# A change to a kernel

A Trainium2 kernel in raw Bass. Each change is traced through the code before it is run; then its result is given, and at the end why.

## The inputs

From the reference program:

~~~python
D_MODEL = 1024
BATCH = 1
SEQ = 512
DEPTH = 1
D_MIX = D_MODEL
CONV_CH = D_MIX // 2
CONV_WIDTH = 31
FOX_HEADS = 8
FOX_HEAD_DIM = 64
FOX_WIDTH = FOX_HEADS * FOX_HEAD_DIM
Q_BLOCK = 128
N_MEM = 256
MEM_HEADS = 4
MEM_HEAD_DIM = 128
MEM_INNER = MEM_HEADS * MEM_HEAD_DIM
D_FF = 4 * D_MODEL
EPS = 1e-6
NEG_INF = -1e30
IN_COLS = 2 * CONV_CH + 3 * FOX_WIDTH + FOX_HEADS
DEPTH_2 = 2
CHUNK = 64
N_EVEN = (DEPTH_2 + 1) // 2
N_ODD = DEPTH_2 // 2
RMS_EPS = 1e-6
DIFF_HEADS = 4
DIFF_HEAD_DIM = 64
DIFF_V_DIM = 2 * DIFF_HEAD_DIM
DIFF_WIDTH = DIFF_HEADS * DIFF_V_DIM
POOL_WINDOWS = (2, 4, 8, 16)
POOL_GROUPS = len(POOL_WINDOWS)
POOL_WIDTH = D_MODEL // 2
POOL_GROUP_DIM = POOL_WIDTH // POOL_GROUPS
AB_IN_WIDTH = 3 * DIFF_WIDTH + POOL_WIDTH
AB_OUT_IN = DIFF_WIDTH + POOL_WIDTH
GLA_HEADS = 4
GLA_KEY_DIM = D_MODEL // 2
GLA_VAL_DIM = D_MODEL
GLA_HK = GLA_KEY_DIM // GLA_HEADS
GLA_HV = GLA_VAL_DIM // GLA_HEADS
GLA_GATE_RANK = 16
GLA_GATE_TEMP = 16.0
def setup_inputs(seed=0):
    out = dict(first_inputs(seed))
    for name, value in second_inputs(seed + 1).items():
        if name != "x":
            out[name + "_2"] = value
    return out
def setup_inputs(seed=0):
    import zlib
    import numpy as np
    out = dict(_drawn_inputs(seed))
    spreads = {}
    factors = {'conv_ln_b': 3.274,
     'norm_mix_2': 3.688,
     'norm_ffn_2': 3.549,
     'norm_final_2': 2.826,
     'ab_lambda_2': 8.0,
     'ab_subln_2': 8.0,
     'gla_b_gk_2': 2.965,
     'gla_norm_2': 8.0}
    for name, (base, spread) in spreads.items():
        noise = np.random.default_rng([zlib.crc32(name.encode()), seed]).standard_normal(out[name].shape)
        drawn = base * np.exp(spread * noise) if base else spread * noise
        out[name] = jnp.asarray(drawn.astype(out[name].dtype))
    for name, factor in factors.items():
        out[name] = (out[name] * factor).astype(out[name].dtype)
    return out
~~~

## The kernel

This version passes the check below. Parts that the changes do not touch are left out, as marked.

~~~python
import itertools
from contextlib import ExitStack
import concourse.bass as bass
from concourse import mybir
P = 128
D = 1024
KT = D // P
S = 512
TT = S // P
NMEM = 256
EPS = 1e-6
F32 = mybir.dt.float32
F32R = mybir.dt.float32r
BF16 = mybir.dt.bfloat16
U8 = mybir.dt.uint8
ALU = mybir.AluOpType
ACT = mybir.ActivationFunctionType
AX = mybir.AxisListType
VEC_LAYOUT = [("mix_pre", 8), ("mix_post", 8), ("mem_pre", 8), ("mem_post", 8), ("memkv", 8),
# ... lines 20 to 26 stand in the diff
    VEC[_n] = _at
    _at += _c
NVEC = _at
CONV_W = 31
PAD = CONV_W - 1
UW = S + PAD
NQ = 73
# ... lines 34 to 37 left out
def each(stages, kind, n):
    return [(f"{p}_{kind}", n) for p in stages]
# ... lines 40 to 46 left out
DIF_T, DIF_O, DIF_F = 4, (5, 6), 7
U_BANKS = (7, 6, 7, 7)
U_READ = {2: 0, 3: 1, 5: 2, 8: 3}
U_DOUBLE = 3
CK_BANKS = (5, 0, 1, 2)
Z_BANKS = (3, 4, 6, 7)
E_BANKS = (5, 2)
# ... lines 54 to 59 stand in the diff
LN_STAT = (6, 8)
LN_XC = 6
LN_SQ = 6
LN_RSQRT = 8
LN_NORM = 8
LN_GATE = 9
ACT_SCALED = 6
FAMILIES = {
# ... lines 68 to 86 left out
    "pv": [("fox_pv", 16), ("mem_pv", 16), ("dif_pv", 16)],
    "high": [("mem_high", 4), ("sub_high", 4), ("gla_high", 8)],
    "low": [("u_low", 4), ("mem_low", 4), ("sub_low", 4), ("gla_low", 8)],
    "read": [("m1_ga_read", 8), ("m1_q_read", 4), ("m1_k_read", 4), ("m1_mk_read", 2),
             ("m2_q_read", 4), ("b_bq_read", 4), ("b_bk_read", 4), ("c_cq_read", 4),
             ("c_ck_read", 4), ("c_cg_read", 8)],
    "quad": [("ga_quad", 3), ("v_quad", 3), ("mv_quad", 1), ("out_quad", 3), ("mq_quad", 3), ("m3_quad", 3),
# ... lines 94 to 102 stand in the diff
    "ln1": [("sg_ln1", 4), ("ff_ln1", 1), ("su_ln1", 4), ("cz_ln1", 4), ("cs_ln1", 8)],
    "elem": [("sg_arg", 4), ("ln_xc", 4), ("ln_norm", 4), ("dif_ocopy", 4),
             ("cz_log", 4), ("cs_arg", 8)],
    "gate": [("sg_done", 4), ("su_done", 4), ("cs_done", 8)],
}
for _kind in ("ln", "rb"):
    FAMILIES[_kind] = [("m1_" + _kind, 1), ("mm_" + _kind, 2)] + each(
# ... lines 110 to 123 left out
def build(nc, xT, memT, wstream, vecs, w_f, w_gk, gk_up, pool_w, bands, ident_d, masks_bf, gla_masks, out):
    ctx = ExitStack()
    with ctx:
        def sb(name, shape, dt=F32):
            return ctx.enter_context(nc.sbuf_tensor(name, shape, dt))
        sems = {}
        def sem(name):
            name = SHARED[name][0] if name in SHARED else name
            if name not in sems:
                sems[name] = ctx.enter_context(nc.semaphore(name))
            return sems[name]
        def nth(name, n):
            return n + SHARED[name][1] if name in SHARED else n
        X = sb("X", [P, KT, S])
        AH = sb("AH", [P, KT, S], F32R)
        AL = sb("AL", [P, KT, S], F32R)
        HH = sb("HH", [P, KT, S], F32R)
        HL = sb("HL", [P, KT, S], F32R)
        RAW = sb("RAW", [P, 4, 1024])
        WH = sb("WH", [P, 4, KT, P], F32R)
        WL = sb("WL", [P, 4, KT, P], F32R)
        Y = sb("Y", [P, KT, S])
        MIX = sb("MIX", [P, 20, S])
        TMP = sb("TMP", [P, 8, S])
        RB = sb("RB", [P, S])
        IDENT = sb("IDENT", [P, P])
        ONES = sb("ONES", [P, P])
# ... lines 151 to 157 stand in the diff
        VC = sb("VC", [P, NVEC])
        ST = sb("ST", [P, 16])
        MAXI = sb("MAXI", [P, 8])
        SUMI = sb("SUMI", [P, 8])
        RC = sb("RC", [P, 4])
        B = [ctx.enter_context(nc.psum_tensor(f"bank{i}", [P, S], F32)) for i in range(8)]
        Yf = Y[:].rearrange("p t n -> p (t n)")
        SUM = TMP[:, 6, :]
        def vec(name, i=0, n=1, parts=P):
            return VC[0:parts, VEC[name] + i:VEC[name] + i + n]
        def f32(ap):
            return ap.bitcast(F32)
# ... lines 170 to 180 left out
        def _(sp):
            sp.dma_start(RAW[:, 0, 0:S], wstream[0, 0, 0][:, 0:S]).then_inc(sem("raw_half"), 16)
            sp.dma_start(X[:, 0, :], xT[:, 0, :]).then_inc(sem("x_first"), 16)
            sp.dma_start(RAW[:, 0, S:2 * S], wstream[0, 0, 0][:, S:2 * S]).then_inc(sem("raw_first0"), 16)
            sp.dma_start(X[:, 1, :], xT[:, 1, :]).then_inc(sem("x_in0"), 16)
            for u in range(1, 4):
                sp.dma_start(RAW[:, u, :], wstream[0, u // 2, u % 2]).then_inc(sem(f"raw_first{u}"), 16)
                sp.dma_start(X[:, 2 * u:2 * u + 2, :], xT[:, 2 * u:2 * u + 2, :]).then_inc(sem(f"x_in{u}"), 16)
# ... lines 189 to 198 left out
        def _(pool):
# ... lines 200 to 203 left out
            def split(i, first):
                for s in range(4):
# ... lines 206 to 218 left out
                    nc.gpsimd.tensor_tensor(
                        WL[:, s, :, :].rearrange("p k n -> p (k n)"), RAW[:, s, :],
                        f32(WH[:, s, :, :].rearrange("p k n -> p (k n)")), ALU.subtract
# ... lines 222 to 224 left out
            for half, (landed, high, ready) in enumerate([("raw_half", "w_half", "half_split"), ("raw_first0", "w_high", "raw_split0")]):
# ... lines 226 to 231 left out
                nc.gpsimd.tensor_tensor(wl, raw, f32(wh), ALU.subtract).then_inc(sem(ready), 1)
# ... lines 233 to 239 left out
        MK = MIX[:, 16:18, :].rearrange("p t (h n) -> p (t h) n", n=NMEM)
# ... lines 241 to 269 left out
        def _(pe):
# ... lines 271 to 344 left out
            def stat(p, cols=False, bank=7):
                pe.wait_ge(sem(f"{p}_sum"), nth(f"{p}_sum", 7 if p in POST_SQ else 6))
                mm(B[bank][:], ONES[:], SUM, start=True, stop=True).then_inc(sem(f"{p}_stat"), 1)
                if cols:
                    for t in range(TT):
                        last = mm(B[6][:, t:t + 1], SUM[:, t * P:(t + 1) * P], ONES[:, 0:1],
                                  start=True, stop=True)
                    last.then_inc(sem(f"{p}_statc"), 1)
            def post_stat(p):
                pe.wait_ge(sem(f"{p}_ysum"), nth(f"{p}_ysum", 7))
                mm(B[7][:], ONES[:], SUM, start=True, stop=False)
                pe.wait_ge(sem(f"{p}_ysq"), nth(f"{p}_ysq", 8))
                mm(B[7][:], ONES[:], TMP[:, 5, :], start=False, stop=True).then_inc(sem(f"{p}_ystat"), 1)
            def attention(p, scores, values, o_place, ready=None):
# ... lines 359 to 361 left out
                for i in range(n_steps + LAG + 1):
# ... lines 363 to 382 left out
                    if 0 <= j < n_steps:
                        h, qt, kl = a["steps"][j]
                        tile = j // a["per_tile"]
                        if j % a["per_tile"] == 0 and tile >= 2:
                            pe.wait_ge(sem(a["ofree"]), nth(a["ofree"], tile - 1))
                        pe.wait_ge(sem(f"{p}_tcopy"), nth(f"{p}_tcopy", j + 1))
                        o = o_place(h, qt, B[a["ob"][tile % 2]])
                        for kb in range(kl // P):
# ... lines 391 to 412 stand in the diff
                    pe.wait_ge(sem("mm_sum"), nth("mm_sum", 5))
                elif j >= 2:
                    pe.wait_ge(sem("m1_q_read"), nth("m1_q_read", j - 1))
                unit(B[1 + j][:], a_high, a_low, n=U0["k"] + j)
            pe.wait_ge(sem("m1_q_read"), nth("m1_q_read", 3))
            mm(B[5][:, 0:NMEM], ONES[:], TMP[:, 4, 0:NMEM], start=True, stop=True).then_inc(sem("mm_stat"), 1)
            for t in range(2):
                last = mm(B[5][:, NMEM + t:NMEM + t + 1], TMP[:, 4, t * P:(t + 1) * P], ONES[:, 0:1],
                          start=True, stop=True)
            last.then_inc(sem("mm_stat"), 1)
# ... lines 423 to 428 left out
            def mem_projections():
                for j in range(4):
# ... lines 431 to 435 left out
                    o = B[3][:, (j % 2) * NMEM:(j % 2 + 1) * NMEM]
# ... lines 437 to 469 left out
            def out_first():
# ... lines 471 to 473 left out
                for k in range(4):
# ... lines 475 to 477 left out
                    for j in range(3):
                        wh = WH[:, k // 2, 4 * (k % 2) + j, :]
                        wl = WL[:, k // 2, 4 * (k % 2) + j, :]
                        mm(B[OUT_BANKS[j]][:], wh, AH[:, k, :], start=(k == 0), stop=False)
                        mm(B[OUT_BANKS[j]][:], wh, AL[:, k, :], start=False, stop=False)
                        mm(B[OUT_BANKS[j]][:], wl, AH[:, k, :], start=False, stop=False)
# ... lines 484 to 504 left out
            for i in range(len(fox) + 3):
# ... lines 506 to 525 left out
                if i == LN_STAT[0]:
                    pe.wait_ge(sem("ln_sum"), nth("ln_sum", 1))
                    mm(B[7][:], ONES[:], TMP[:, 3, :], start=True, stop=True).then_inc(sem("ln_stat"), 1)
                if i == LN_STAT[1]:
                    pe.wait_ge(sem("ln_sum"), nth("ln_sum", 2))
                    mm(B[7][:], ONES[:], TMP[:, 3, :], start=True, stop=True).then_inc(sem("ln_stat"), 1)
# ... lines 532 to 588 left out
            for j in range(4):
                s = j
                pe.wait_ge(sem(f"raw_split{s}"), nth(f"raw_split{s}", U0["mo"] // 4 + 1))
                for half in range(2):
# ... lines 593 to 602 left out
                    last.then_inc(sem("mo_half" if half == 0 else "unit_done"), 1)
# ... lines 604 to 610 left out
            def fin_stat(half):
                pe.wait_ge(sem("tail_sum"), nth("tail_sum", half + 1))
                mm(B[TAIL_STAT[half]][:, HALVES[half]], ONES[:], SUM[:, HALVES[half]], start=True, stop=True).then_inc(sem("tail_stat"), 1)
# ... lines 614 to 668 left out
            pe.wait_ge(sem("lam_prod"), nth("lam_prod", 1))
            pe.wait_ge(sem("b_rc"), nth("b_rc", 1))
            mm(B[6][:, 0:2], ONES[0:64, :], ST[0:64, 8:10], start=True, stop=True).then_inc(sem("lam_sum"), 1)
# ... lines 672 to 709 left out
                    pe.wait_ge(sem("pool_r"), nth("pool_r", g + 1))
# ... lines 711 to 775 left out
            pe.wait_ge(sem("c_wgk"), nth("c_wgk", 1))
# ... lines 777 to 949 left out
        def _(act):
# ... lines 951 to 954 left out
                nc.scalar.activation(buf, src, ACT.Ln, scale=1.0 / n, bias=vec("eps")).then_inc(sem(f"{p}_ln"), 1)
# ... lines 956 to 973 left out
                nc.scalar.activation(RC[:, 0:n], B[bank][:, 0:n], ACT.Ln, scale=1.0 / D, bias=vec("eps")).then_inc(sem(f"{p}_lnc"), 1)
# ... lines 975 to 1025 left out
                nc.scalar.activation(AH[:, t, :], X[:, t, :], ACT.Copy, scale=vec("mix_pre", t)).then_inc(sem("m1_ah"), 1)
                if t >= 2:
                    act.wait_ge(sem("m1_al"), nth("m1_al", t - 1))
                nc.scalar.activation(B[4 + t % 2][:], X[:, t, :], ACT.Copy, scale=vec("mix_pre", t)).then_inc(sem("m1_xg"), 1)
# ... lines 1030 to 1037 left out
            act.wait_ge(sem("gk_clear"), nth("gk_clear", 1))
            for g in range(4):
                act.dma_start(GT[32 * g:32 * g + 16, 1, :], gk_up).then_inc(sem("gkup_in"), 16)
# ... lines 1041 to 1044 left out
                act.wait_ge(sem("m1_ga_read"), nth("m1_ga_read", j + 1 if j < 2 else j + 3))
# ... lines 1046 to 1064 left out
                    act.wait_ge(sem("m1_ga_read"), nth("m1_ga_read", 8))
                elif t == 2:
                    act.wait_ge(sem("m1_f_z"), nth("m1_f_z", 1))
# ... lines 1068 to 1070 left out
            act.wait_ge(sem("m1_f_z"), nth("m1_f_z", 2))
# ... lines 1072 to 1082 left out
            act.wait_ge(sem("mm_stat"), nth("mm_stat", 2))
            nc.scalar.activation(TMP[:, 4, NMEM:S], B[5][:, 0:NMEM], ACT.Ln, scale=1.0 / D, bias=vec("eps")).then_inc(sem("mm_ln"), 1)
            nc.scalar.activation(ST[:, 0:2], B[5][:, NMEM:NMEM + 2], ACT.Ln, scale=1.0 / D, bias=vec("eps")).then_inc(sem("mm_ln"), 1)
# ... lines 1086 to 1168 left out
                  else act.wait_ge(sem("mo_half"), nth("mo_half", t // 2 + 1)), lambda t: B[t % 4])
# ... lines 1170 to 1205 left out
            act.wait_ge(sem("lam_sum"), nth("lam_sum", 1))
# ... lines 1207 to 1213 left out
            def pool_out(g):
# ... lines 1215 to 1217 left out
                nc.scalar.activation(Y[:, 6, :], B[DIF_F][:], ACT.Copy, scale=vec("pool_scale", g)).then_inc(sem("pool_hi"), 1)
# ... lines 1219 to 1223 left out
            def head_rsqrt(h):
                o = B[DIF_O[h % 2]][:]
                act.wait_ge(sem("sub_stat"), nth("sub_stat", h + 1))
                nc.scalar.activation(o, o, ACT.Ln, scale=1.0 / P, bias=vec("eps")).then_inc(sem("sub_ln"), 1)
# ... lines 1228 to 1315 left out
            def gate(j):
# ... lines 1317 to 1319 left out
                nc.scalar.activation(GT[:, j % 2, :], GT[:, j % 2, :], ACT.Exp).then_inc(sem("cs_done"), 1)
# ... lines 1321 to 1329 left out
            for h in range(4):
# ... lines 1331 to 1336 left out
                nc.scalar.activation(GT[:, 2, :], B[3][:], ACT.Square).then_inc(sem("gla_osq"), 1)
                nc.scalar.activation(GT[:, 3, :], B[4][:], ACT.Square).then_inc(sem("gla_osq"), 1)
                act.wait_ge(sem("gla_ostat"), nth("gla_ostat", h + 1))
                nc.scalar.activation(B[5][:], B[5][:], ACT.Ln, scale=1.0 / 256, bias=vec("eps")).then_inc(sem("gla_oln"), 1)
# ... lines 1341 to 1350 left out
            for t in range(KT - 2):
                act.wait_ge(sem("f1_x"), nth("f1_x", t + 1))
                nc.scalar.activation(Y[:, t, :], X[:, t, :], ACT.Square).then_inc(sem("fin_xsq"), 1)
            def tail_square(n):
                t, c = KT - 2 + n % 2, HALVES[n // 2]
                act.wait_ge(sem("tail_x"), nth("tail_x", n + 1))
                nc.scalar.activation(Y[:, t, c], X[:, t, c], ACT.Square).then_inc(sem("tail_sq"), 1)
            def tail_rsqrt(half):
                o = B[TAIL_STAT[half]][:, HALVES[half]]
                act.wait_ge(sem("tail_stat"), nth("tail_stat", half + 1))
                nc.scalar.activation(o, o, ACT.Ln, scale=1.0 / D, bias=vec("eps")).then_inc(sem("tail_ln"), 1)
# ... lines 1362 to 1370 left out
        def _(dve):
            v = nc.vector
            count = {}
            def done(ins, name):
                count[name] = count.get(name, 0) + 1
                return count[name]
            def own(ins, name):
                dve.wait_ge(sem(name), nth(name, done(ins, name)))
            def low(p, t, gain):
                dve.wait_ge(sem(f"{p}_ah"), nth(f"{p}_ah", t + 1))
                done(v.scalar_tensor_tensor(out=AL[:, t, :], in0=X[:, t, :], scalar=vec(gain, t),
                                            in1=f32(AH[:, t, :]), op0=ALU.mult, op1=ALU.subtract).then_inc(sem(f"{p}_al"), 1), f"{p}_al")
            def square_sum(p, t):
                if t == 3:
                    dve.wait_ge(sem(f"{p}_xsq"), nth(f"{p}_xsq", 4))
                    own(v.tensor_tensor(Y[:, 0:2, :], Y[:, 0:2, :], Y[:, 2:4, :], ALU.add).then_inc(sem(f"{p}_sum"), 1), f"{p}_sum")
                    done(v.tensor_tensor(SUM, Y[:, 0, :], Y[:, 1, :], ALU.add).then_inc(sem(f"{p}_sum"), 1), f"{p}_sum")
                elif t > 3:
                    dve.wait_ge(sem(f"{p}_xsq"), nth(f"{p}_xsq", t + 1))
                    dve.wait_ge(sem(f"{p}_sum"), nth(f"{p}_sum", t - 2))
                    own(v.tensor_tensor(SUM, SUM, Y[:, t, :], ALU.add).then_inc(sem(f"{p}_sum"), 1), f"{p}_sum")
            def read_rows(first, j, bank, name, dst, scale=1.0, rb=RB[:], in_quad=None):
# ... lines 1393 to 1396 left out
                if scale == 1.0:
                    ins = v.tensor_tensor(dst, bank, rb, ALU.mult)
                else:
                    ins = v.scalar_tensor_tensor(out=dst, in0=bank, scalar=scale, in1=rb, op0=ALU.mult, op1=ALU.mult)
                return done(ins.then_inc(sem(name), 1), name)
            def maxima(p, i):
# ... lines 1403 to 1405 left out
                for s in range(a["subs"]):
# ... lines 1407 to 1410 left out
                    done(v.tensor_reduce(MAXI[:, n % 8:n % 8 + 1], B[a["sbanks"][(i % rot) * a["subs"] + s]][:, 0:kl],
                                         AX.X, ALU.max, negate=True).then_inc(sem(f"{p}_max"), 1), f"{p}_max")
            def probabilities(p, i):
# ... lines 1414 to 1418 left out
                own(v.reciprocal(SUMI[:, n % 8:n % 8 + subs], SUMI[:, n % 8:n % 8 + subs]).then_inc(sem("dve_step"), 1), "dve_step")
# ... lines 1420 to 1422 left out
                else:
                    p1 = TMP[:, (i % 3) * subs + 1, 0:kl]
                    own(v.tensor_scalar(p1, p1, SUMI[:, n % 8 + 1:n % 8 + 2], ST[:, 12:13], ALU.mult, ALU.mult).then_inc(sem(f"{p}_recip"), 1), f"{p}_recip")
                    done(v.scalar_tensor_tensor(out=p0, in0=p0, scalar=SUMI[:, n % 8:n % 8 + 1], in1=p1,
                                                op0=ALU.mult, op1=ALU.subtract).then_inc(sem(f"{p}_probs"), 1), f"{p}_probs")
# ... lines 1428 to 1434 left out
                    if each:
                        each(i)
            def split_out(p, m, base):
                dve.wait_ge(sem(f"{p}_high"), nth(f"{p}_high", m + 1))
                done(v.tensor_tensor(HL[:, base + m, :], B[ATT[p]["ob"][m % 2]][:], f32(HH[:, base + m, :]),
                                     ALU.subtract).then_inc(sem(f"{p}_low"), 1), f"{p}_low")
            def sigmoid_arg(dst, src, buf):
# ... lines 1442 to 1448 stand in the diff
                own(v.tensor_tensor(SUM, SUM, B[POST_SQ["m1"][t % 2]][:], ALU.add).then_inc(sem("m1_sum"), 1), "m1_sum")
            for t in range(KT):
                dve.wait_ge(sem("m1_xg"), nth("m1_xg", t + 1))
                done(v.tensor_tensor(AL[:, t, :], B[4 + t % 2][:], f32(AH[:, t, :]), ALU.subtract).then_inc(sem("m1_al"), 1), "m1_al")
                if t >= 2:
# ... lines 1454 to 1461 stand in the diff
                for c in range(0, 4, 2):
                    for j in range(CONV_W):
                        for cc in (c, c + 1):
                            w = vec("conv_w", cc * CONV_W + j)
                            acc = B[6 + cc % 2][:]
                            if count.get("conv", 0) >= 2:
                                dve.wait_ge(sem("conv"), nth("conv", count["conv"] - 1))
                            if j == 0:
                                ins = v.tensor_scalar(acc, U[:, cc, 0:S], w, vec("conv_b", cc), ALU.mult, ALU.add)
                            else:
                                ins = v.scalar_tensor_tensor(out=SG[:, cc, :] if j == CONV_W - 1 else acc, in0=U[:, cc, j:j + S],
                                                             scalar=w, in1=acc, op0=ALU.mult, op1=ALU.add)
# ... lines 1474 to 1476 left out
            def conv(n):
                for _ in range(n):
                    next(taps, None)
            def read_ga(p, dst):
                return read_rows(U0["ga"], p, B[p if p < 4 else (4 + p - 4) % 6][:], "m1_ga_read", dst, in_quad="ga_quad")
# ... lines 1482 to 1484 left out
            def value_scaled(j):
# ... lines 1486 to 1491 left out
                own(v.tensor_tensor(o, o, RB[:], ALU.mult).then_inc(sem("dve_step"), 1), "dve_step")
            def gated(j):
                p = (2, 3, 6, 7)[j]
                dve.wait_ge(sem("sg_done"), nth("sg_done", j + 1))
                done(v.tensor_tensor(U[:, j, PAD:UW], B[p if p < 4 else p - 6][:], SG[:, j, :], ALU.mult).then_inc(sem("m1_ga_read"), 1), "m1_ga_read")
# ... lines 1497 to 1504 left out
            dve.wait_ge(sem("m1_ga_read"), nth("m1_ga_read", 4))
# ... lines 1506 to 1508 left out
            conv(4)
            gate_arg(2)
            read_ga(5, SG[:, 3, :])
            conv(4)
            gate_arg(3)
            for j in (2, 3):
# ... lines 1515 to 1530 stand in the diff
                dve.wait_ge(sem("mm_xsq"), nth("mm_xsq", 2))
                own(v.tensor_tensor(B[1][:], TMP[:, 0, :], B[1][:], ALU.add).then_inc(sem("mm_sum"), 1), "mm_sum")
                dve.wait_ge(sem("mm_xsq"), nth("mm_xsq", 3))
                own(v.tensor_tensor(TMP[:, 1, :], TMP[:, 1, :], B[2][:], ALU.add).then_inc(sem("mm_sum"), 1), "mm_sum")
                own(v.tensor_tensor(TMP[:, 0, 0:NMEM], TMP[:, 1, NMEM:S], B[1][:, NMEM:S], ALU.add).then_inc(sem("mm_sum"), 1), "mm_sum")
                own(v.tensor_tensor(B[1][:, 0:NMEM], TMP[:, 1, 0:NMEM], B[1][:, 0:NMEM], ALU.add).then_inc(sem("mm_sum"), 1), "mm_sum")
                done(v.tensor_tensor(TMP[:, 4, 0:NMEM], TMP[:, 0, 0:NMEM], B[1][:, 0:NMEM], ALU.add).then_inc(sem("mm_sum"), 1), "mm_sum")
            for j in range(4):
                read_rows(U0["q"], j, B[(3 + j) % 6][:], "m1_q_read", Q[:, j, :], scale=64 ** -0.5)
                if j == 0:
                    dve.wait_ge(sem("ff_ln1"), nth("ff_ln1", 1))
                    own(sigmoid_arg(TMP[0:8, 7, :], TMP[0:8, 7, :], TMP[0:8, 6, :]).then_inc(sem("dve_step"), 1), "dve_step")
                    own(v.tensor_tensor_scan(out=CUM, data0=ONES[0:8, 0:1].to_broadcast([8, S]), data1=TMP[0:8, 7, :],
                                             initial=0.0, op0=ALU.mult, op1=ALU.subtract).then_inc(sem("cum"), 1), "cum")
                if j == 1:
                    dve.wait_ge(sem("cum_high"), nth("cum_high", 1))
                    done(v.tensor_tensor(TMP[0:8, 7, :], CUM, CUM3[0:8, :], ALU.subtract).then_inc(sem("cum_rest"), 1), "cum_rest")
                if j == 2:
                    dve.wait_ge(sem("cum_mid0"), nth("cum_mid0", 1))
                    done(v.tensor_tensor(CUM3[64:72, :], TMP[0:8, 7, :], CMID[:], ALU.subtract).then_inc(sem("cum_low"), 1), "cum_low")
# ... lines 1551 to 1557 left out
            def read_mk(j):
                dve.wait_ge(sem("mm_rb"), nth("mm_rb", 1))
                dve.wait_ge(sem("unit_done"), nth("unit_done", U0["mk"] + 2 * j + 2))
                done(v.tensor_tensor(MK[:, 2 * j:2 * j + 2, :], B[3][:].rearrange("p (h n) -> p h n", n=NMEM),
                                     TMP[:, 4, NMEM:S].unsqueeze(1).to_broadcast([P, 2, NMEM]), ALU.mult).then_inc(sem("m1_mk_read"), 1), "m1_mk_read")
            def conv_tail(i):
                if i == LN_SUM[0]:
                    conv(4 * CONV_W)
                    dve.wait_ge(sem("conv"), nth("conv", 4 * CONV_W))
                    own(v.tensor_tensor(YTAIL, SG[:, 0:2, :], SG[:, 2:4, :], ALU.add).then_inc(sem("dve_step"), 1), "dve_step")
                    done(v.tensor_tensor(TMP[:, 3, :], YTAIL[:, 0, :], YTAIL[:, 1, :], ALU.add).then_inc(sem("ln_sum"), 1), "ln_sum")
                if i == LN_XC:
                    dve.wait_ge(sem("ln_stat"), nth("ln_stat", 1))
                    for c in range(4):
                        done(v.scalar_tensor_tensor(out=SG[:, c, :], in0=B[7][:], scalar=-1.0 / (4 * P), in1=SG[:, c, :],
                                                    op0=ALU.mult, op1=ALU.add).then_inc(sem("ln_xc"), 1), "ln_xc")
                if i == LN_SUM[1]:
                    dve.wait_ge(sem("ln_sq"), nth("ln_sq", 4))
                    own(v.tensor_tensor(Y[:, 0:2, :], Y[:, 0:2, :], Y[:, 2:4, :], ALU.add).then_inc(sem("dve_step"), 1), "dve_step")
                    done(v.tensor_tensor(TMP[:, 3, :], Y[:, 0, :], Y[:, 1, :], ALU.add).then_inc(sem("ln_sum"), 1), "ln_sum")
                c = 2 * (i - LN_NORM)
                if 0 <= c < 4:
# ... lines 1580 to 1582 left out
                    for cc in (c, c + 1):
                        dve.wait_ge(sem("ln_norm"), nth("ln_norm", cc + 1))
                        done(v.tensor_scalar(SG[:, cc, :], SG[:, cc, :], vec("ln_g", cc), vec("ln_b", cc),
                                             ALU.mult, ALU.add).then_inc(sem("ln_aff"), 1), "ln_aff")
            def conv_gate(i):
# ... lines 1588 to 1592 left out
                if 0 <= c < 4:
                    dve.wait_ge(sem("su_done"), nth("su_done", c + 1))
                    u = B[6 + c % 2][:]
                    own(v.tensor_tensor(u, SG[:, c, :], u, ALU.mult).then_inc(sem("u_done"), 1), "u_done")
                    own(v.tensor_scalar(AH[:, c, :], u, 1.0, 1.0, ALU.mult, ALU.mult).then_inc(sem("u_high"), 1), "u_high")
                    done(v.tensor_tensor(AL[:, c, :], u, f32(AH[:, c, :]), ALU.subtract).then_inc(sem("u_low"), 1), "u_low")
            def fox_split(m):
                dve.wait_ge(sem("fox_high"), nth("fox_high", m + 1))
                done(v.tensor_tensor(HL[:, 4 + m, :], B[FOX_O][:], f32(HH[:, 4 + m, :]),
                                     ALU.subtract).then_inc(sem("fox_low"), 1), "fox_low")
            fox = fox_steps()
            for i in range(len(fox) + 4):
                if i < len(fox):
                    for half in range(2):
# ... lines 1607 to 1610 left out
                        done(v.tensor_reduce(MAXI[:, n % 8:n % 8 + 1], B[FOX_S[n % 3]][:, 0:fox[i][2]],
                                             AX.X, ALU.max, negate=True).then_inc(sem("fox_max"), 1), "fox_max")
# ... lines 1613 to 1621 left out
                if ACT_SCALED < i <= len(fox):
# ... lines 1623 to 1625 left out
                    own(v.reciprocal(SUMI[:, n:n + 2], SUMI[:, n:n + 2]).then_inc(sem("dve_step"), 1), "dve_step")
# ... lines 1627 to 1641 left out
            def y_sum(p):
                for t in range(KT - 1):
                    dve.wait_ge(sem(f"{p}_ysq"), nth(f"{p}_ysq", t + 1))
                    if t == 0:
                        own(v.tensor_copy(SUM, TMP[:, 4, :]).then_inc(sem(f"{p}_ysum"), 1), f"{p}_ysum")
                    else:
                        own(v.tensor_tensor(SUM, SUM, TMP[:, 4 + t % 2, :], ALU.add).then_inc(sem(f"{p}_ysum"), 1), f"{p}_ysum")
            def x_update(p, q, gain):
                o = B[POST_T[q]][:]
                def scaled(t):
                    return done(v.tensor_tensor(o, Y[:, t, :], B[7][:], ALU.mult).then_inc(sem("dve_step"), 1), "dve_step")
                def add_square(t):
                    dve.wait_ge(sem(f"{q}_xsq"), nth(f"{q}_xsq", t + 1))
                    own(v.tensor_tensor(SUM, SUM, B[POST_SQ[q][t % 2]][:], ALU.add).then_inc(sem(f"{q}_sum"), 1), f"{q}_sum")
                dve.wait_ge(sem(f"{p}y_rb"), nth(f"{p}y_rb", 1))
                n = scaled(0)
                for t in range(KT):
                    dve.wait_ge(sem("dve_step"), nth("dve_step", n))
                    done(v.tensor_tensor(X[:, t, :], X[:, t, :], o, ALU.add).then_inc(sem(f"{p}_x"), 1), f"{p}_x")
# ... lines 1661 to 1677 left out
            def tail_x(p, n):
# ... lines 1679 to 1684 left out
                own(v.tensor_tensor(o, Y[:, t, c], o, ALU.add).then_inc(sem("tail_step"), 1), "tail_step")
                own(v.tensor_tensor(o, o, RB[:, c], ALU.mult).then_inc(sem("tail_step"), 1), "tail_step")
                done(v.tensor_tensor(X[:, t, c], X[:, t, c], o, ALU.add).then_inc(sem("tail_x"), 1), "tail_x")
            def tail_sum(half):
                c = HALVES[half]
                dve.wait_ge(sem("tail_sq"), nth("tail_sq", 2 * half + 1))
                own(v.tensor_tensor(SUM[:, c], SUM[:, c], Y[:, KT - 2, c], ALU.add).then_inc(sem("tail_step"), 1), "tail_step")
                dve.wait_ge(sem("tail_sq"), nth("tail_sq", 2 * half + 2))
                done(v.tensor_tensor(SUM[:, c], SUM[:, c], Y[:, KT - 1, c], ALU.add).then_inc(sem("tail_sum"), 1), "tail_sum")
# ... lines 1694 to 1699 left out
            def mlp(p, name, q=None, gain=None, post=False, tail=False):
                own(v.memset(Y[:], 0.0).then_inc(sem("dve_step"), 1), "dve_step")
                def up(i):
                    for j in range(KT):
# ... lines 1704 to 1708 left out
                        v.tensor_tensor(HL[:, j, :], TMP[:, 4 + j % 2, :], f32(HH[:, j, :]),
                                        ALU.subtract).then_inc(sem(f"{p}_hlow"), 1)
                def down(i):
                    for j in range(KT):
                        dve.wait_ge(sem("unit_done"), nth("unit_done", U0[name] + 16 * i + 8 + j + 1))
                        v.tensor_tensor(Y[:, j, :], Y[:, j, :], B[4 + j % 2][:],
                                        ALU.add).then_inc(sem(f"{p}_yread"), 1)
# ... lines 1716 to 1722 left out
                for j in range(KT - 2 if tail else KT):
# ... lines 1724 to 1726 left out
                    if post and j == KT - 1:
                        o = B[4 + j % 2][:]
                        v.tensor_tensor(o, Y[:, j, :], o, ALU.add).then_inc(sem(f"{p}_yread"), 1)
                        dve.wait_ge(sem(f"{p}_yread"), nth(f"{p}_yread", 8 * i + j + 1))
                        done(v.tensor_tensor(o, o, RB[:], ALU.mult).then_inc(sem(f"{p}_ys"), 1), f"{p}_ys")
                        continue
                    v.tensor_tensor(Y[:, j, :], Y[:, j, :], B[4 + j % 2][:], ALU.add).then_inc(sem(f"{p}_yread"), 1)
                    dve.wait_ge(sem(f"{p}_yread"), nth(f"{p}_yread", 8 * i + j + 1))
                    n = done(v.tensor_tensor(Y[:, j, :], Y[:, j, :], RB[:], ALU.mult).then_inc(sem(f"{p}_ys"), 1), f"{p}_ys")
# ... lines 1736 to 1738 left out
                    else:
                        dve.wait_ge(sem(f"{p}_ys"), nth(f"{p}_ys", n))
                        done(v.tensor_tensor(X[:, j, :], X[:, j, :], Y[:, j, :], ALU.add).then_inc(sem(f"{p}_x"), 1), f"{p}_x")
# ... lines 1742 to 1774 left out
            done(v.tensor_tensor(ST[0:64, 8:10], vec("lam", 0, 2, 64), vec("lam", 2, 2, 64), ALU.mult).then_inc(sem("lam_prod"), 1), "lam_prod")
            done(v.tensor_scalar(ST[:, 13:14], vec("subln"), 0.8, None, ALU.mult).then_inc(sem("dve_step"), 1), "dve_step")
            dve.wait_ge(sem("lam_exp"), nth("lam_exp", 1))
            own(v.tensor_tensor(ST[:, 12:13], ST[:, 10:11], ST[:, 11:12], ALU.subtract).then_inc(sem("dve_step"), 1), "dve_step")
            own(v.tensor_scalar(ST[:, 12:13], ST[:, 12:13], 0.2, None, ALU.add).then_inc(sem("dve_step"), 1), "dve_step")
            def pool_rows(g):
# ... lines 1781 to 1783 left out
                done(v.tensor_copy(Y[:, 5, :], B[DIF_F][:]).then_inc(sem("pool_r"), 1), "pool_r")
            def pool_split(g):
                dve.wait_ge(sem("pool_hi"), nth("pool_hi", 2 * g + 2))
                done(v.tensor_tensor(HL[:, g, :], Y[:, 6, :], f32(HH[:, g, :]), ALU.subtract).then_inc(sem("pool_low"), 1), "pool_low")
# ... lines 1788 to 1795 left out
            def head_split(h):
                dve.wait_ge(sem("sub_high"), nth("sub_high", h + 1))
                done(v.tensor_tensor(HL[:, 4 + h, :], SG[:, h, :], f32(HH[:, 4 + h, :]), ALU.subtract).then_inc(sem("sub_low"), 1), "sub_low")
# ... lines 1799 to 1813 left out
            def x_add(p, name, q, gain, banks=(0, 1, 2, 3, 4, 5, 0, 1)):
                for t in range(KT):
# ... lines 1816 to 1819 left out
                    done(v.tensor_tensor(X[:, t, :], X[:, t, :], B[banks[t]][:], ALU.add).then_inc(sem(f"{p}_x"), 1), f"{p}_x")
# ... lines 1821 to 1826 left out
            own(v.memset(WGK, 0.0).then_inc(sem("dve_step"), 1), "dve_step")
            done(v.tensor_tensor(WGK[:, :, 0:16], GT[:, 0, 0:128].rearrange("p (k n) -> p k n", n=16),
                                 vec("mix2_1", 0, KT).unsqueeze(2).to_broadcast([P, KT, 16]), ALU.mult).then_inc(sem("c_wgk"), 1), "c_wgk")
# ... lines 1830 to 1834 left out
            own(v.memset(TMP[:, 5, :], 1.0).then_inc(sem("dve_step"), 1), "dve_step")
            own(v.memset(TMP[:, 5, 0:S:P], 0.0).then_inc(sem("dve_step"), 1), "dve_step")
            dve.wait_ge(sem("gkup_in"), nth("gkup_in", 16 * 4))
            dve.wait_ge(sem("c_gk_done"), nth("c_gk_done", 1))
            done(v.tensor_tensor(GT[:, 2, :], B[4][:], RB[:], ALU.mult).then_inc(sem("c_gk_read"), 1), "c_gk_read")
            def logit(h):
                dve.wait_ge(sem("c_z_done"), nth("c_z_done", h + 1))
                done(v.tensor_scalar(BC[:, h, :], B[Z_BANKS[h]][:], vec("b_gk", h), None, ALU.add).then_inc(sem("c_z_read"), 1), "c_z_read")
            def cumulate(h):
                dve.wait_ge(sem("cz_ln1"), nth("cz_ln1", h + 1))
                own(sigmoid_arg(BC[:, h, :], BC[:, h, :], TMP[:, 0, :]).then_inc(sem("cz_log"), 1), "cz_log")
                done(v.tensor_tensor_scan(out=BC[:, h, :], data0=TMP[:, 5, :], data1=BC[:, h, :], initial=0.0,
                                          op0=ALU.mult, op1=ALU.add).then_inc(sem("gla_b"), 1), "gla_b")
# ... lines 1848 to 1861 left out
            def level_diff(n):
# ... lines 1863 to 1869 left out
                done(v.tensor_tensor(TMP[:, n % 2, :].rearrange("p (b w) -> p b w", w=2 * s), bp,
                                     b[:, :, s - 1:s].to_broadcast([P, S // (2 * s), 2 * s]), ALU.subtract).then_inc(sem("gla_d"), 1), "gla_d")
# ... lines 1872 to 1914 left out
            def silu_gate(j):
                dve.wait_ge(sem("cs_ln1"), nth("cs_ln1", j + 1))
                own(sigmoid_arg(GT[:, j % 2, :], Y[:, j, :], GT[:, j % 2, :]).then_inc(sem("cs_arg"), 1), "cs_arg")
                dve.wait_ge(sem("cs_done"), nth("cs_done", j + 1))
                done(v.tensor_tensor(Y[:, j, :], Y[:, j, :], GT[:, j % 2, :], ALU.mult).then_inc(sem("cs_end"), 1), "cs_end")
# ... lines 1920 to 1923 left out
            for h in range(4):
# ... lines 1925 to 1929 left out
                own(v.tensor_copy(states[0], upd[0]).then_inc(sem("gla_st"), 1), "gla_st")
                for c in (1, 2):
                    own(v.scalar_tensor_tensor(out=states[c], in0=states[c - 1], scalar=EL[:, h, c:c + 1],
                                               in1=upd[c], op0=ALU.mult, op1=ALU.add).then_inc(sem("gla_st"), 1), "gla_st")
# ... lines 1934 to 1938 left out
                done(v.tensor_tensor(GT[:, 2, :], GT[:, 2, :], GT[:, 3, :], ALU.add).then_inc(sem("gla_ss"), 1), "gla_ss")
                dve.wait_ge(sem("cs_end"), nth("cs_end", 2 * h + 2))
                for vt in range(2):
                    t = 2 * h + vt
                    done(v.scalar_tensor_tensor(out=Y[:, t, :], in0=B[3 + vt][:], scalar=vec("gla_norm", t),
# ... lines 1944 to 1951 left out
                for vt in range(2):
                    t = 2 * h + vt
                    dve.wait_ge(sem("gla_high"), nth("gla_high", t + 1))
                    done(v.tensor_tensor(HL[:, t, :], Y[:, t, :], f32(HH[:, t, :]), ALU.subtract).then_inc(sem("gla_low"), 1), "gla_low")
# ... lines 1956 to 1960 left out
def kernel(**inputs):
    import numpy as np
    import concourse.bacc as bacc
    from concourse.bass_utils import run_bass_kernel_spmd as run
    g = {k: np.asarray(v) for k, v in inputs.items()}
# ... lines 1966 to 1973 left out
    def quad_first(w):
        return np.concatenate([quads(w[:, 0:S]), units(w[:, S:])])
# ... lines 1976 to 1981 left out
    stream = [quads(np.concatenate([w_in[:, 512:768], w_in[:, 0:256]], 1)), units(w_in[:, 768:1024]),
# ... lines 1983 to 1987 left out
    stream += [quads(ab[:, 0:512]), units(ab[:, 512:1024]), quads(ab[:, 1024:1536]), quads(ab[:, 1536:2048]),
               quad_first(np.concatenate([g["ab_w_out_2"][0][512:], g["ab_w_out_2"][0][:512]]))] + ffn(g["ffn_w1_2"][0], g["ffn_w2_2"][0])
    stream += [quads(gla[:, 0:512]), units(gla[:, 512:1024]), quads(gla[:, 1024:2048]), units(gla[:, 2048:3072]),
               quad_first(g["gla_w_out_2"][0])] + ffn(g["ffn_w1_2"][1], g["ffn_w2_2"][1])
    wstream = np.concatenate(stream).reshape(NQ, 2, 2, P, KT * P)
    def col(v):
        return v.reshape(-1, P).T
    vecs = np.zeros((P, NVEC), np.float32)
    def put(name, v):
        vecs[0:v.shape[0], VEC[name]:VEC[name] + v.shape[1]] = v
    for name, src in [("mix_pre", g["norm_mix_pre"][0]), ("mix_post", g["norm_mix_post"][0]),
# ... lines 1999 to 2002 left out
                      ("ffn2_1", g["norm_ffn_2"][1]), ("final", g["norm_final_2"]),
                      ("conv_b", g["conv_b"][0]), ("ln_g", g["conv_ln_g"][0]), ("ln_b", g["conv_ln_b"][0]),
                      ("subln", g["ab_subln_2"][0]), ("pool_scale", g["pool_scale_2"][0]),
                      ("b_gk", g["gla_b_gk_2"][0]), ("gla_norm", g["gla_norm_2"][0])]:
        put(name, col(src))
    put("conv_w", g["conv_w"][0].reshape(CONV_W, 4, P).transpose(2, 1, 0).reshape(P, 4 * CONV_W))
# ... lines 2009 to 2014 stand in the diff
    for h in range(8):
        masks[[h, 32 + h, 64 + h], 3 + h] = 1
    masks[:, 0] = np.eye(P)
    masks[:, 1] = np.where(i[None, :] <= i[:, None], 0, neg)
    masks[:, 2] = np.where(i[None, :] // 64 <= i[:, None] // 64, 0, neg)
    gm = np.zeros((P, 8, P), np.float32)
    gm[:, 0] = np.eye(P)
    for l, s in enumerate(LEVELS):
        j, q = i[:, None], i[None, :]
        q = q[:, np.arange(P) % (2 * s) >= s]
        gm[:, l + 1, 0:P // 2] = (j // (2 * s) == q // (2 * s)) & (j % (2 * s) < s)
    j, q = i[:, None], i[None, :]
    bands = np.zeros((P, 4, 3, P), np.float32)
    for w in range(4):
        n = 2 << w
        near = (j <= q) & (j > q - n)
        bands[:, w, 0] = near / np.minimum(q + 1, n) - np.eye(P)
        bands[:, w, 1] = near / n - np.eye(P)
        bands[:, w, 2] = (j > q - n + P) / n
    bf = mybir.dt.np(BF16)
    arrays = {
        "xT": g["x"][0].T.reshape(KT, P, S).transpose(1, 0, 2),
        "memT": g["mem"][0].T.reshape(KT, P, NMEM).transpose(1, 0, 2),
# ... lines 2038 to 2044 left out
        "ident": np.eye(P, dtype=np.float32),
        "masks": masks.astype(bf),
        "gla_masks": gm.astype(np.uint8),
# ... lines 2048 to 2050 left out
    for name, a in arrays.items():
        a = np.ascontiguousarray(a)
# ... lines 2053 to 2057 left out
    got = np.asarray(r.results[0]["out"])
    return got.transpose(1, 0, 2).reshape(D, S).T.reshape(1, S, D)
~~~

## The check

Each version is built for the chip and then run in the instruction-level simulator with its race detector on. The run must end, and the outputs must be finite and agree with the reference within bounds. A version can fail by a data race, a semaphore race, a deadlock, NaN or inf, wrong values, a read of memory that it has not written, or a refusal by the build. The simulator fills memory that was never written with NaN and refuses most reads of bytes that still belong to an earlier tile.

## Change 1, to the kernel above

~~~diff
--- before.py
+++ after.py
@@ -20,7 +20,7 @@
               ("mlp_pre", 8), ("mlp_post", 8), ("mix2_0", 8), ("mix2_1", 8), ("ffn2_0", 8),
               ("ffn2_1", 8), ("final", 8), ("conv_w", 4 * 31), ("conv_b", 4), ("ln_g", 4),
               ("ln_b", 4), ("b_forget", 1), ("subln", 1), ("pool_scale", 4), ("b_gk", 4),
-              ("gla_norm", 8), ("lam", 4), ("eps", 1)]
+              ("gla_norm", 8), ("lam", 4), ("eps", 1), ("fsum", 8)]
 VEC = {}
 _at = 0
 for _n, _c in VEC_LAYOUT:
@@ -54,6 +54,7 @@
 COUT_BANKS = (6, 7, 0, 1, 2, 3, 4, 5)
 VALUES_AHEAD = 2
 TAPS = 6
+OPENING = 5
 MK_READ = (2, 6)
 MV_READ = (10, 14)
 LN_SUM = (5, 7)
@@ -94,9 +95,9 @@
              ("bq_quad", 3), ("bv_quad", 3), ("bu_quad", 3), ("bout_quad", 3), ("f0_quad", 3), ("cq_quad", 3), ("cv0_quad", 3),
              ("cv1_quad", 3), ("cout_quad", 3), ("f1_quad", 3)],
     "v_read": [("m1_v_read", 4), ("m1_mv_read", 2), ("b_v_read", 4), ("b_u_read", 4), ("c_v_read", 8)],
-    "small": [("m1_f_done", 1), ("mm_stat", 2), ("ln_stat", 2), ("mo_half", 4), ("lam_sum", 1),
+    "small": [("m1_f_done", 1), ("m1_f_sum", 1), ("mm_stat", 2), ("ln_stat", 2), ("mo_half", 4), ("lam_sum", 1),
               ("sub_stat", 4), ("c_gk_done", 1), ("c_z_done", 4)],
-    "prep": [("m1_wf", 2), ("m1_f_z", 2), ("lam_prod", 1), ("pool_r", 4), ("c_wgk", 1),
+    "prep": [("m1_wf", 1), ("m1_f_z", 2), ("lam_prod", 1), ("pool_r", 4), ("c_wgk", 1),
              ("c_gk_read", 1)],
     "spabs": [("sg_spabs", 4), ("ff_spabs", 1), ("su_spabs", 4), ("cz_spabs", 4), ("cs_spabs", 8)],
     "spexp": [("sg_spexp", 4), ("ff_spexp", 1), ("su_spexp", 4), ("cz_spexp", 4), ("cs_spexp", 8)],
@@ -151,7 +152,7 @@
         BF = sb("BF", [P, 11, P], BF16)
         CUM3 = sb("CUM3", [72, S], BF16)
         CMID = sb("CMID", [8, S], BF16)
-        WF = sb("WF", [P, 2, 240], F32R)
+        WF = sb("WF", [P, KT, 32])
         GT = sb("GT", [P, 4, S])
         EL = sb("EL", [P, 4, 8])
         GM = sb("GM", [P, 8, P], U8)
@@ -391,22 +392,30 @@
                             last = mm(o, values(h, kb), TMP[:, 6 + j % 2, kb * P:(kb + 1) * P],
                                       start=(kb == 0), stop=(kb == kl // P - 1))
                         last.then_inc(sem(f"{p}_pv"), 1)
+            pe.wait_ge(sem("ones"), nth("ones", 1))
+            pe.wait_ge(sem("gk_clear"), nth("gk_clear", 1))
+            for _ in range(OPENING):
+                mm(B[3][:, 0:NMEM], ONES[:], GT[:, 1, 0:NMEM], start=True, stop=True)
             quad(U0["ga"], B[0:4], a_high, a_low, "ga_quad", tiles_ready("m1_al"), None, tiles_ready("m1_ah"))
-            pe.wait_ge(sem("ones"), nth("ones", 1))
             stat("m1", cols=True)
             for j in range(4):
                 if j >= 2:
                     pe.wait_ge(sem("m1_ga_read"), nth("m1_ga_read", j - 1))
                 unit(B[(4 + j) % 6][:], a_high, a_low, n=U0["ga"] + 4 + j)
-            pe.wait_ge(sem("m1_wf"), nth("m1_wf", 2))
+            pe.wait_ge(sem("m1_wf"), nth("m1_wf", 1))
             pe.wait_ge(sem("m1_ga_read"), nth("m1_ga_read", 3))
             for k in range(KT):
-                mm(B[2][:], WF[:, 0, 8 * k:8 * k + P], AH[:, k, :], start=(k == 0), stop=False)
-                mm(B[2][:], WF[:, 0, 8 * k:8 * k + P], AL[:, k, :], start=False, stop=False)
-                last = mm(B[2][:], WF[:, 1, 8 * k:8 * k + P], AH[:, k, :], start=False, stop=(k == KT - 1))
+                g = k % 4
+                last = mm(B[2][32 * g:32 * g + 32, :], WF[:, k, :], X[:, k, :], start=(k < 4), stop=(k >= 4))
             last.then_inc(sem("m1_f_done"), 1)
             for j in range(4):
                 pe.wait_ge(sem("m1_ga_read"), nth("m1_ga_read", 4 + j))
+                if j == 2:
+                    pe.wait_ge(sem("m1_ga_read"), nth("m1_ga_read", 7))
+                    pe.wait_ge(sem("m1_f_z"), nth("m1_f_z", 1))
+                    mm(B[0][0:8, :], VC[:, VEC["fsum"]:VEC["fsum"] + 8], TMP[:, 7, :], start=True, stop=True).then_inc(sem("m1_f_sum"), 1)
+                if j == 3:
+                    pe.wait_ge(sem("m1_f_z"), nth("m1_f_z", 2))
                 unit(B[(3 + j) % 6][:], a_high, a_low, n=U0["q"] + j)
             for j in range(4):
                 if j == 0:
@@ -1442,7 +1451,7 @@
                 return v.scalar_tensor_tensor(out=dst, in0=src, scalar=0.0, in1=buf, op0=ALU.min, op1=ALU.subtract)
             done(v.memset(ONES[:], 1.0).then_inc(sem("ones"), 1), "ones")
             done(v.memset(GT[:, 1, :], 0.0).then_inc(sem("gk_clear"), 1), "gk_clear")
-            own(v.memset(f32(WF[:]), 0.0).then_inc(sem("dve_step"), 1), "dve_step")
+            own(v.memset(WF[:], 0.0).then_inc(sem("dve_step"), 1), "dve_step")
             dve.wait_ge(sem("vec_in"), nth("vec_in", 16))
             def first_square(t):
                 dve.wait_ge(sem("m1_xsq"), nth("m1_xsq", t + 1))
@@ -1454,8 +1463,8 @@
                     first_square(t - 1)
             first_square(KT - 1)
             dve.wait_ge(sem("wf_in"), nth("wf_in", 16))
-            own(v.tensor_scalar(WF[:, 0, 0:64], TMP[:, 7, 0:64], 1.0, 1.0, ALU.mult, ALU.mult).then_inc(sem("m1_wf"), 1), "m1_wf")
-            done(v.tensor_tensor(WF[:, 1, 0:64], TMP[:, 7, 0:64], f32(WF[:, 0, 0:64]), ALU.subtract).then_inc(sem("m1_wf"), 1), "m1_wf")
+            own(v.tensor_tensor(WF[:, :, 0:8], TMP[:, 7, 0:64].rearrange("p (k n) -> p k n", n=8),
+                                vec("mix_pre", 0, KT).unsqueeze(2).to_broadcast([P, KT, 8]), ALU.mult).then_inc(sem("m1_wf"), 1), "m1_wf")
             done(v.memset(U[:, :, 0:PAD], 0.0).then_inc(sem("dve_step"), 1), "dve_step")
             dve.wait_ge(sem("m1_rb"), nth("m1_rb", 1))
             def conv_taps():
@@ -1515,16 +1524,19 @@
                 value_scaled(j)
                 conv(4)
                 gated(j)
+                if j == 2:
+                    dve.wait_ge(sem("m1_f_done"), nth("m1_f_done", 1))
+                    own(v.tensor_tensor(TMP[:, 7, :], B[2][:], RB[:], ALU.mult).then_inc(sem("m1_f_z"), 1), "m1_f_z")
             dve.wait_ge(sem("m1_ga_read"), nth("m1_ga_read", 8))
             conv(4)
-            dve.wait_ge(sem("m1_f_done"), nth("m1_f_done", 1))
-            own(v.tensor_tensor(TMP[0:8, 7, :], B[2][0:8, :], RB[0:8, :], ALU.mult).then_inc(sem("m1_f_z"), 1), "m1_f_z")
-            own(v.tensor_scalar(TMP[0:8, 7, :], TMP[0:8, 7, :], vec("b_forget", parts=8), None, ALU.add).then_inc(sem("m1_f_z"), 1), "m1_f_z")
             done(v.memset(CUM3[:], 0.0).then_inc(sem("dve_step"), 1), "dve_step")
             for t in range(KT):
                 dve.wait_ge(sem("mm_ah"), nth("mm_ah", t + 1))
                 dve.wait_ge(sem("mm_copy"), nth("mm_copy", 2 * (t // 2) + 2))
                 done(v.tensor_tensor(ML[:, t, :], mem_bank(t), f32(MH[:, t, :]), ALU.subtract).then_inc(sem("mm_al"), 1), "mm_al")
+                if t == 1:
+                    dve.wait_ge(sem("m1_f_sum"), nth("m1_f_sum", 1))
+                    own(v.tensor_scalar(TMP[0:8, 7, :], B[0][0:8, :], vec("b_forget", parts=8), None, ALU.add).then_inc(sem("m1_f_z"), 1), "m1_f_z")
                 if t in (3, 5):
                     conv(2)
             def mem_sum():
@@ -2009,6 +2021,7 @@
     put("b_forget", g["b_forget"][0].reshape(8, 1))
     put("lam", g["ab_lambda_2"][0][[0, 2, 1, 3]].T)
     put("eps", np.full((P, 1), EPS, np.float32))
+    put("fsum", (np.arange(P)[:, None] % 32 == np.arange(8)[None, :]).astype(np.float32))
     i = np.arange(P)
     neg = np.float32(-1e30)
     masks = np.zeros((P, 11, P), np.float32)
~~~

### Trace

1. The diff in order.
   - `VEC_LAYOUT` gains `("fsum", 8)` after `eps`.
   - `OPENING = 5` is new.
   - Family "small" gains `m1_f_sum` (1) after `m1_f_done`. In "prep", `m1_wf` drops from 2 to 1.
   - `WF` goes from `[P, 2, 240]` F32R to `[P, KT, 32]` F32.
   - PE gets waits on `ones` and `gk_clear` plus five matmuls into `B[3][:, 0:256]`.
   - The forget projection becomes eight matmuls into four quadrants of B[2].
   - The q loop gains a summing matmul into `B[0][0:8, :]` at j=2 and a wait at j=3.
   - DVE: the WF memset loses `f32`, and one multiply fills WF. `m1_f_z` 1 moves into the j=2 gate trip on 128 partitions, and `m1_f_z` 2 moves into the `mm_al` loop at t=1.
   - The host fills `fsum`.

2. Space and vector columns. WF falls from 1920 to 1024 bytes per partition, and VC grows by 32 bytes, so the net is a shrink. `put("fsum", ...)` writes `[128, 8]` at `VEC["fsum"]`, and `NVEC` follows the layout. `vec_in` is waited on by DVE before `m1_wf`. PE reads those columns only after `m1_f_z` 1, so it is ordered after the load.

3. Shared counts. In "small", PE increments `m1_f_done` (1), `m1_f_sum` (2), then `mm_stat` (3, 4). Program order is the forget matmuls, q trip j=2, then the mem statistic, so it agrees. In "prep", DVE increments `m1_wf` (1) and `m1_f_z` (2, 3). PE's `nth("m1_wf", 1)` is 1, and `m1_f_z` 1 and 2 are 2 and 3. `own` counts each name separately and gives the same numbers. Each sequence has one producing engine, so no wait is met by a stray increment.

4. Do the opening matmuls read settled bytes? ONES and `GT[:, 1, :]` are DVE memsets carrying `ones` and `gk_clear`, and both are waited on. The removed `ones` wait is earlier on the same queue, so `stat` stays covered. Bank 3 is written next by the quad, on PE, with its own first start. The passing quad fills banks 0 to 3 as soon as the first tile is ready, while the `m1_xg` copies use 4 and 5. The Trainium skill says matmuls start and complete in program order, so the two writers of bank 3 are ordered.

5. Can the load of `gk_up` overwrite `GT[:, 1, :]` under the opening reads? ACT waits for `gk_clear` 1 and then issues `act.dma_start(GT[32 * g:32 * g + 16, 1, :], gk_up)`. That wait alone says nothing about PE. The DMA sits after ACT's eight-tile `m1_ah`/`m1_xg` loop, whose printed waits are on DVE only. Lines 1030 to 1037 stand between and are left out. The first `m1_ga_read` needs RB, which ACT makes from `m1_stat`, and PE issues `m1_stat` behind the opening matmuls. If that RB work precedes the DMA, the read is ordered. The printed lines neither prove nor refute it, so this place stays open as a risk.

6. Forget weights. DVE waits for `wf_in`, then writes `WF[:, :, 0:8]` from `TMP[:, 7, 0:64]` viewed as (k n), times `mix_pre` column k. The old windows `8 * k` used that same layout. `AH + AL` was `X * mix_pre`, so moving the gain into the weight keeps the product. Columns 8 to 31 are zero from the memset, which `own` completed. The broadcast shape `[P, 8, 8]` agrees on all operands, and all are SBUF fp32, legal on DVE.

7. Forget matmuls. For k=0, g=0, output `B[2][0:32]`, start. For k=3, g=3, rows 96:128, start. For k=4, g=0, no start, stop. For k=7, rows 96:128, stop. The Trainium skill says a first matmul clears only the bank and the quadrants it writes, so the four groups are independent and each holds two terms. The start partitions 0, 32, 64 and 96 are legal column tiles. Both operands are now fp32, as with ONES and SUM. Could X be unordered to PE? DVE's `first_square(7)` waits for `m1_xsq` 8, an ACT read of X[7], before `m1_wf`. That chain reaches PE if ACT waits on the x loads before reading X, as its existing reads need.

8. Bank 2 itself. The quad's third output is read by `gated(0)`, which is the third `m1_ga_read` increment; PE waits for 3. DVE then reads all of B[2] after `m1_f_done`. All 128 rows have been written, by 32-wide stationary operands. ACT's t == 2 wait is still `m1_f_z` 1, which is now exactly the read of B[2], so its reuse is guarded.

9. `TMP[:, 7, :]` now takes 128 partitions. The earlier reader was the `m1_wf` multiply, complete under `own`. PE reads it after `m1_f_z` 1. DVE overwrites rows 0:8 after `m1_f_sum`. No printed line uses rows 8 to 127 in between. Row 32g+n holds head n of group g, and `fsum` is 1 where p % 32 equals n, so the output is the sum over the four groups. RB has the same row on every partition, so scaling first is sound.

10. Bank 0. Units ga j=0..3 go to banks 4, 5, 0, 1, and q j=0..3 to 3, 4, 5, 0. `gated(2)` reads bank 0 and is the seventh increment. PE waits for 7 before the sum. Could ACT's mem copies live in bank 0? The passing q3 unit wrote bank 0 after only `m1_ga_read` 7, before ACT's mem start at 8 is ordered with it, so mem use of that bank would already have collided. The j=3 wait for `m1_f_z` 2 puts q3's write behind the DVE read of `B[0][0:8]`.

11. Is there a cycle? DVE at gate j=2 waits for `m1_f_done`; PE needs `m1_wf` and `m1_ga_read` 3, both earlier. PE at q j=2 needs `m1_ga_read` 7 and `m1_f_z` 1, both produced without later PE work. DVE at t=1 needs `mm_ah` 2 and `mm_copy` 2 from ACT, of which the `mm_copy` tiles started after `m1_ga_read` 8, and then `m1_f_sum`. PE at j=3 needs only that DVE step. ACT's t == 2 wait is already met, and its wait for `m1_f_z` 2 is printed after those tiles. No loop closes.

12. Weighing. Arithmetic, counts, banks and waits agree on every printed path. The riskiest new access is PE's read of `GT[:, 1, 0:256]` against the `gk_up` DMA. It is ordered if ACT's RB work, behind `m1_stat`, comes before the DMA in the omitted lines. RB is needed early, which makes that order likely. The rest closes through `m1_ga_read` 7 and the two `m1_f_z` waits. The forecast is a pass, with a race as the remaining risk.

Verdict before the run: it passes the check (chance of passing: 77 in 100).

### Result

The version failed with a data race.

~~~text
RaceCondition: Single-core race (core 0)
WRITE(GT) without proper synchronization with prior op READ(GT) which is PE instruction #5, but this WRITE is only synchronized with PE instructions through #0. The current op is SDMA packets on HWDGE queue of Activation (qActDynamicHW) engines 0,1,2,3,4,5,6,7,8,9,10,11,12,13,14,15 (#6 on engine 0).
Prior Instruction I-188 :  PE Matmult out=[dt.float32@bank3_set:[[512, 128], [1, 256]]] in=[dt.float32@GT_set+512:[[2048, 128], [1, 256]], dt.float32@ONES_set:[[128, 128], [1, 128]]] start_tensor_calc=True stop_tensor_calc=True tile_size=(128, 128) tile_position=(0, 0) 
Current Instruction I-7944 : ACT DMACopy wait:S[gk_clear]>=1 out=[dt.float32@GT_set+512:[[2048, 16], [1, 512]]] in=[dt.float32@gk_up_set:[[512, 16], [1, 512]]] queue=qActDynamicHW mode=Copy oob_is_err=True cce_op=AluOpType.bypass single_packet=False ant_dge_precooked=True  update:S[gkup_in]+=16
~~~

## Trying a fix

Step 5 named this risk. The write is `act.dma_start` into `GT[32 * g:32 * g + 16, 1, :]`, the read an opening matmul. "Through #0" refutes its likely order through RB. ACT must wait for the fifth opening matmul, so PE has to signal it: `m1_open`, first in "small".

~~~diff
--- before.py
+++ after.py
@@ -96,5 +96,5 @@
              ("cv1_quad", 3), ("cout_quad", 3), ("f1_quad", 3)],
     "v_read": [("m1_v_read", 4), ("m1_mv_read", 2), ("b_v_read", 4), ("b_u_read", 4), ("c_v_read", 8)],
-    "small": [("m1_f_done", 1), ("m1_f_sum", 1), ("mm_stat", 2), ("ln_stat", 2), ("mo_half", 4), ("lam_sum", 1),
+    "small": [("m1_open", 1), ("m1_f_done", 1), ("m1_f_sum", 1), ("mm_stat", 2), ("ln_stat", 2), ("mo_half", 4), ("lam_sum", 1),
               ("sub_stat", 4), ("c_gk_done", 1), ("c_z_done", 4)],
     "prep": [("m1_wf", 1), ("m1_f_z", 2), ("lam_prod", 1), ("pool_r", 4), ("c_wgk", 1),
@@ -396,5 +396,6 @@
             pe.wait_ge(sem("gk_clear"), nth("gk_clear", 1))
             for _ in range(OPENING):
-                mm(B[3][:, 0:NMEM], ONES[:], GT[:, 1, 0:NMEM], start=True, stop=True)
+                last = mm(B[3][:, 0:NMEM], ONES[:], GT[:, 1, 0:NMEM], start=True, stop=True)
+            last.then_inc(sem("m1_open"), 1)
             quad(U0["ga"], B[0:4], a_high, a_low, "ga_quad", tiles_ready("m1_al"), None, tiles_ready("m1_ah"))
             stat("m1", cols=True)
@@ -1046,4 +1047,5 @@
             act.dma_start(GT[:, 0, 0:128], w_gk).then_inc(sem("wgk_in"), 16)
             act.wait_ge(sem("gk_clear"), nth("gk_clear", 1))
+            act.wait_ge(sem("m1_open"), nth("m1_open", 1))
             for g in range(4):
                 act.dma_start(GT[32 * g:32 * g + 16, 1, :], gk_up).then_inc(sem("gkup_in"), 16)
~~~

The last opening matmul completes after the other four, so ACT's wait orders all five reads before the DMAs. PE needs only `ones` and `gk_clear` there, so no cycle arises. Every later "small" count shifts by one through `nth`, and all increments come from PE in program order. No semaphore or space is added. The remaining risk is a second fault in the forget path, hidden until now. Chance of passing: 86 in 100.

The patched version passed the check.

The pass, in the simulator and not on a chip, confirms that the wait on `m1_open` orders the reported pair. The patch cures the fault and keeps the whole change; the `gk_up` DMAs can no longer be issued beside the opening matmuls. That PE has to signal the fifth matmul itself is too strong: a wait on later PE work, which completes after it, would also do. "All increments come from PE" rests partly on left-out lines, such as those raising `sub_stat`.

## Why change 1 failed

The deciding rule, that a write must be ordered after an earlier read, comes from the message. Before the change no opening matmul read GT, so `gk_clear` sufficed for the memset and the DMA.

Chip, not run: the late read could see `gk_up` values, but the product goes only to `B[3]`, and a read cannot damage the DMA's data. The quad's lines are left out; if its first matmul into `B[3]` starts a group of its own, as step 4 takes it, then by the Trainium skill's PSUM rule for a group's first matmul the product is overwritten, and likely only the checker objects.

The trace in hindsight. Step 5 found the exact pair but did not follow it to a finding. It noted correctly that the wait for `gk_clear` "says nothing about PE", then supposed: "If that RB work precedes the DMA, the read is ordered." Step 12 turned this into "RB is needed early, which makes that order likely" and forecast a pass. No printed line supports that order, and the opening matmuls had no `then_inc`. On those lines the new reader is unordered, and that should have carried the verdict.

The recounts of bytes (1920 to 1024), `m1_ga_read` 3 and 7, and the "small" and "prep" sequences hold for the version that was traced.

To carry over. When a change adds a reader of a buffer that a DMA or another engine later overwrites, look for a wait, direct or through other engines, that carries the reader's completion to the engine that issues the overwrite; a semaphore from the earlier memset orders each of them after the memset, not against one another.
